# A change to a kernel

A Trainium2 kernel in Tile. Each change is traced through the code before it is run; then its result is given, and at the end why.

## The inputs

From the reference program:

~~~python
D_MODEL = 1024
BATCH = 1
SEQ = 512
DEPTH = 1
N_HEADS = 8
HEAD_DIM = 64
N_KV = 2
GQA = N_HEADS // N_KV
CMP_BLOCK = 32
CMP_STRIDE = 16
SLC_BLOCK = 64
N_SLC = 16
WINDOW = 512
Q_BLOCK = 128
SLC_Q_BLOCK = 64
FORCE_SCORE = 1e4
SCALE = 1.0 / math.sqrt(HEAD_DIM)
CONV_WIDTH = D_MODEL
CONV_K = 3
D_FF = 4 * D_MODEL
EPS = 1e-6
NEG_INF = -1e30
QW = N_HEADS * HEAD_DIM
KVW = N_KV * HEAD_DIM
SPLITS = (QW, KVW, KVW, KVW, KVW, KVW, KVW, 3 * N_HEADS,
          CONV_WIDTH, CONV_WIDTH, CONV_WIDTH, D_MODEL, D_MODEL)
PROJ_WIDTH = sum(SPLITS)
SPLIT_POINTS = tuple(int(v) for v in np.cumsum(SPLITS)[:-1])
kernel_name = "hybrid_nsa_shortconv_gated_block"
_drawn_inputs = setup_inputs
def setup_inputs(seed: int = 0) -> dict:
    key = jax.random.key(seed)
    ks = jax.random.split(key, 16)
    nrm = jax.random.normal
    L = DEPTH
    return {
        "x": nrm(ks[0], (BATCH, SEQ, D_MODEL), jnp.float32),
        "norm1_g": 1.0 + 0.1 * nrm(ks[1], (L, D_MODEL), jnp.float32),
        "w_in": nrm(ks[2], (L, D_MODEL, PROJ_WIDTH), jnp.float32) * D_MODEL ** -0.5,
        "q_norm_g": 1.0 + 0.1 * nrm(ks[3], (L, HEAD_DIM), jnp.float32),
        "k_norm_g": 1.0 + 0.1 * nrm(ks[4], (L, 3, HEAD_DIM), jnp.float32),
        "cmp_pos_k": 0.1 * nrm(ks[5], (L, CMP_BLOCK, HEAD_DIM), jnp.float32),
        "cmp_pos_v": 0.1 * nrm(ks[6], (L, CMP_BLOCK, HEAD_DIM), jnp.float32),
        "w_cmp_k": nrm(ks[7], (L, CMP_BLOCK * HEAD_DIM, HEAD_DIM), jnp.float32) * (CMP_BLOCK * HEAD_DIM) ** -0.5,
        "w_cmp_v": nrm(ks[8], (L, CMP_BLOCK * HEAD_DIM, HEAD_DIM), jnp.float32) * (CMP_BLOCK * HEAD_DIM) ** -0.5,
        "conv_w": nrm(ks[9], (L, CONV_K, CONV_WIDTH), jnp.float32) * CONV_K ** -0.5,
        "w_branch_a": nrm(ks[10], (L, QW, D_MODEL), jnp.float32) * QW ** -0.5,
        "w_branch_b": nrm(ks[11], (L, CONV_WIDTH, D_MODEL), jnp.float32) * CONV_WIDTH ** -0.5,
        "w_out": nrm(ks[12], (L, D_MODEL, D_MODEL), jnp.float32) * D_MODEL ** -0.5,
        "norm2_g": 1.0 + 0.1 * nrm(ks[13], (L, D_MODEL), jnp.float32),
        "w_up": nrm(ks[14], (L, D_MODEL, D_FF), jnp.float32) * D_MODEL ** -0.5,
        "w_down": nrm(ks[15], (L, D_FF, D_MODEL), jnp.float32) * D_FF ** -0.5,
    }
def setup_inputs(seed=0):
    import zlib
    import numpy as np
    out = dict(_drawn_inputs(seed))
    spreads = {}
    factors = {'q_norm_g': 3.747, 'k_norm_g': 4.887, 'cmp_pos_k': 8.0}
    for name, (base, spread) in spreads.items():
        noise = np.random.default_rng([zlib.crc32(name.encode()), seed]).standard_normal(out[name].shape)
        drawn = base * np.exp(spread * noise) if base else spread * noise
        out[name] = __import__('jax').numpy.asarray(drawn.astype(out[name].dtype))
    for name, factor in factors.items():
        out[name] = (out[name] * factor).astype(out[name].dtype)
    return out
~~~

## The kernel

This version passes the check below.

~~~python
from contextlib import ExitStack
import concourse.bass as bass
import concourse.tile as tile
from concourse import mybir
F32 = mybir.dt.float32
F32R = mybir.dt.float32r
AF = mybir.ActivationFunctionType
ALU = mybir.AluOpType
AX = mybir.AxisListType
PSUM = bass.MemoryType.PSUM
P = 128
S = 512
DM = 1024
NH = 8
HD = 64
NT = S // P
NKO = DM // P
NFF = 4 * DM // P
EPS = 1e-6
NEG = -1.0e30
WMAX = 1024
Q0, KC0, VC0, KS0, VS0, KW0, VW0, G0 = 0, 512, 640, 768, 896, 1024, 1152, 1280
CB0, CC0, CX0, GA0, GB0 = 1304, 2328, 3352, 4376, 5400
C_POSK, C_POSV, C_GQ, C_GK, C_CW = 0, 16, 32, 33, 36
C_QS, C_SL, C_ID, C_DD, C_DC, C_MK = 60, 68, 76, 204, 716, 844
C_ALL = 972
class Weights:
    def __init__(self, nc, raw, hl, flat, sizes):
        self.nc, self.raw, self.hl, self.flat = nc, raw, hl, flat
        self.sizes = sizes
        self.offs = [0]
        for n in sizes:
            self.offs.append(self.offs[-1] + P * n)
        self.loaded = {}
        self.parts = {}
        self.nl = 0
        self.step = 0
        self.ns = 0
    def load_to(self, i):
        while self.nl <= min(i, len(self.sizes) - 1):
            k, n = self.nl, self.sizes[self.nl]
            t = self.raw.tile([P, WMAX], F32, name="w_raw", tag="w_raw")
            src = self.flat[self.offs[k] : self.offs[k] + P * n].rearrange("(p n) -> p n", p=P)
            self.nc.sync.dma_start(t[:, :n], src)
            self.loaded[k] = t
            self.nl += 1
    def split_step(self):
        nc, k = self.nc, self.ns
        if k >= len(self.sizes):
            return
        n = self.sizes[k]
        if self.step == 0:
            self.load_to(k)
            hi = self.hl.tile([P, WMAX], F32R, name="w_hi", tag="w_hi")
            lo = self.hl.tile([P, WMAX], F32R, name="w_lo", tag="w_lo")
            self.parts[k] = (hi, lo)
        hi, lo = self.parts[k]
        t = self.loaded[k]
        v = slice(0, n // 2) if self.step < 2 else slice(n // 2, n)
        if self.step % 2 == 0:
            nc.scalar.activation(hi[:, v], t[:, v], AF.Copy)
        else:
            nc.vector.tensor_tensor(lo[:, v], t[:, v], hi[:, v].bitcast(F32), ALU.subtract)
        self.step = (self.step + 1) % 4
        if self.step == 0:
            self.loaded.pop(k)
            self.ns += 1
            self.load_to(self.ns + 2)
    def split_to(self, i):
        while self.ns <= min(i, len(self.sizes) - 1):
            self.split_step()
    def get(self, i):
        self.split_to(i)
        return self.parts[i]
def layer(tc, flat, sizes, x, cst, wck, wcv, g1, g2, out):
    nc = tc.nc
    top = ExitStack()
    def pool(name, bufs=1, psum=False, side=None):
        kw = dict(name=name, bufs=bufs, reuse_waits="tile")
        if psum:
            kw["space"] = PSUM
        if side:
            kw["side"] = side
        es = ExitStack()
        p = es.enter_context(tc.tile_pool(**kw))
        return p, es.close
    top.enter_context(tc.manual_schedule())
    cp, close_cp = pool("cp")
    wraw, close_wraw = pool("wraw", 3)
    whl, close_whl = pool("whl", 4)
    xtp, close_xtp = pool("xtp")
    qkv, close_qkv = pool("qkv")
    sp, close_sp = pool("sp", side="right")
    pre, close_pre = pool("pre")
    ps_t, close_ps_t = pool("ps_t", 2, psum=True, side="left")
    ps_tr, close_ps_tr = pool("ps_tr", 2, psum=True, side="left")
    ps_acc, close_ps_acc = pool("ps_acc0", 4, psum=True, side="left")
    W = Weights(nc, wraw, whl, flat, sizes)
    xs = [sp.tile([P, DM], F32, name=f"x{c}") for c in range(NT)]
    g1b = sp.tile([P, DM], F32, name="g1b")
    cs = cp.tile([P, C_ALL], F32, name="cs")
    warm = cp.tile([P, 1], F32, name="warm")
    nc.vector.memset(warm, 1.0)
    nc.scalar.activation(warm, warm, AF.Sqrt)
    def load_x(c):
        nc.sync.dma_start(xs[c], x[c * P : (c + 1) * P, :])
    for b in range(2):
        nc.sync.dma_start(xs[0][:, b * 512 : b * 512 + 512], x[0:P, b * 512 : b * 512 + 512])
    nc.sync.dma_start(g1b, g1.partition_broadcast(P))
    nc.scalar.dma_start(cs[:, C_ID : C_ID + P], cst[:, C_ID : C_ID + P])
    W.load_to(1)
    load_x(1)
    W.load_to(2)
    wck_t = pre.tile([P, 16, HD], F32, name="wck_t")
    wcv_t = pre.tile([P, 16, HD], F32, name="wcv_t")
    ident = cs[:, C_ID : C_ID + P]
    junk = sp.tile([P, DM], F32, name="junk")
    st1 = cp.tile([P, NT], F32, name="st1")
    xh = xtp.tile([P, NKO, S], F32R, name="xh")
    xl = xtp.tile([P, NKO, S], F32R, name="xl")
    def rms_scale(dst, ss, n):
        nc.vector.tensor_scalar(dst, ss, 1.0 / n, EPS, op0=ALU.mult, op1=ALU.add)
        nc.scalar.activation(dst, dst, AF.Sqrt)
        nc.vector.reciprocal(dst, dst)
    def norm_chunk(c):
        ss = st1[:, c : c + 1]
        if c == 0:
            nc.scalar.activation(junk[:, :512], xs[c][:, :512], AF.Square, accum_out=ss)
            nc.vector.tensor_tensor_reduce(
                junk[:, 512:], xs[c][:, 512:], xs[c][:, 512:], 1.0, 0.0,
                op0=ALU.mult, op1=ALU.add, accum_out=warm,
            )
            nc.vector.tensor_tensor(ss, ss, warm, ALU.add)
        else:
            nc.scalar.activation(junk, xs[c], AF.Square, accum_out=ss)
        rms_scale(ss, ss, DM)
        for b in range(2):
            v = slice(b * 512, b * 512 + 512)
            nc.vector.scalar_tensor_tensor(
                xs[c][:, v], xs[c][:, v], ss, g1b[:, v], op0=ALU.mult, op1=ALU.mult
            )
    def transpose_chunk(psp, src, hi, lo, c):
        for kk in range(2):
            pt = psp.tile([P, 4, P], F32, name="ptr", tag="tr")
            for k in range(4):
                ko = 4 * kk + k
                nc.tensor.transpose(pt[:, k, :], src[:, ko * P : (ko + 1) * P], ident)
            h = hi[:, 4 * kk : 4 * kk + 4, c * P : (c + 1) * P]
            nc.scalar.activation(h, pt, AF.Copy)
            nc.vector.tensor_tensor(
                lo[:, 4 * kk : 4 * kk + 4, c * P : (c + 1) * P], pt, h.bitcast(F32), ALU.subtract
            )
    def mm3(ps, a, b, start, stop):
        nc.tensor.matmul(ps, a[0], b[0], start=start, stop=False)
        nc.tensor.matmul(ps, a[0], b[1], start=False, stop=False)
        nc.tensor.matmul(ps, a[1], b[0], start=False, stop=stop)
    q_sb = pre.tile([P, NT, 512], F32, name="q_sb")
    q_ss = cp.tile([P, NT, NH], F32, name="q_ss")
    sq = pre.tile([P, 512], F32, name="sq")
    norm_chunk(0)
    W.split_to(0)
    transpose_chunk(ps_tr, xs[0], xh, xl, 0)
    load_x(2)
    load_x(3)
    nc.sync.dma_start(cs[:, :C_ID], cst[:, :C_ID])
    nc.sync.dma_start(cs[:, C_ID + P :], cst[:, C_ID + P :])
    nc.sync.dma_start(wck_t, wck.rearrange("p (l e) -> p l e", e=HD))
    nc.sync.dma_start(wcv_t, wcv.rearrange("p (l e) -> p l e", e=HD))
    W.split_to(1)
    norm_chunk(1)
    W.split_to(3)
    def xpart(ko, c):
        t = slice(c * P, (c + 1) * P)
        return xh[:, ko, t], xl[:, ko, t]
    for c in range(NT):
        ps = ps_acc.tile([P, 512], F32, name="acc", tag="acc")
        for kp in range(4):
            hi, lo = W.get(kp)
            for k in range(2):
                ko = 2 * kp + k
                w = slice(k * 512, (k + 1) * 512)
                mm3(ps, xpart(ko, c), (hi[:, w], lo[:, w]), ko == 0, ko == NKO - 1)
            if kp == 1 and c + 1 < NT:
                transpose_chunk(ps_tr, xs[c + 1], xh, xl, c + 1)
                if c + 2 < NT:
                    norm_chunk(c + 2)
            if c == NT - 1 and kp < 3:
                W.split_to(4 + kp)
        nc.scalar.activation(q_sb[:, c, :], ps, AF.Copy)
        nc.scalar.activation(sq, ps, AF.Square)
        nc.vector.tensor_reduce(
            q_ss[:, c, :], sq.rearrange("p (h d) -> p h d", d=HD), AX.X, ALU.add
        )
    rms_scale(q_ss, q_ss, HD)
    for c in range(NT):
        v = q_sb[:, c, :].rearrange("p (h d) -> p h d", d=HD)
        (nc.gpsimd if c % 2 else nc.vector).tensor_tensor(
            v, v, q_ss[:, c, :].unsqueeze(2).to_broadcast([P, NH, HD]), ALU.mult
        )
    close_sp()
    zp, close_zp = pool("zp", side="right")
    cvp, close_cvp = pool("cvp", 2, side="right")
    items = []
    pos = [0]
    due = []
    def later(k, fn):
        due.append((pos[0] + k, fn))
    def slot():
        pos[0] += 1
        for d in [d for d in due if d[0] <= pos[0]]:
            due.remove(d)
            d[1]()
        if items and items[0][0] <= pos[0]:
            items.pop(0)[1]()
    def drain():
        while items or due:
            slot()
    def tile_t(ci, rhs, nko, psp, tag="acc"):
        ps = psp.tile([P, S], F32, name="acc", tag=tag)
        tile_t_into(ps, ci, rhs, nko)
        return ps
    def tile_t_into(ps, ci, rhs, nko, n0=0, n1=S, ahead=2):
        hi, lo = W.get(ci)
        for ko in range(nko):
            w = slice(ko * P, (ko + 1) * P)
            mm3(
                ps[:, n0:n1],
                (hi[:, w], lo[:, w]),
                (rhs[0][:, ko, n0:n1], rhs[1][:, ko, n0:n1]),
                ko == 0,
                ko == nko - 1,
            )
            if W.ns <= ci + ahead and ko % 2 == 0:
                W.split_step()
            slot()
        W.split_to(ci + ahead)
    KAB = {}
    for nm in ("ka", "kb", "va", "vb"):
        KAB[nm] = pre.tile([P, 8, 2, 32], F32, name=nm)
        if nm[1] == "b":
            nc.gpsimd.memset(KAB[nm][:, :, :, 31:32], 0.0)
    def cmp_rows(ps, nm, cpos):
        k = 0
        for half, ab in enumerate("ab"):
            dst = KAB[nm + ab]
            n = 32 - half
            for g in range(2):
                for par in range(2):
                    o = slice(par * HD, (par + 1) * HD)
                    src = ps[g * HD : (g + 1) * HD, :].rearrange(
                        "d (c l two) -> d two l c", two=2, l=8
                    )[:, par, :, half:]
                    pp = cs[o, cpos + 8 * half : cpos + 8 * half + 8]
                    k += 1
                    later(k // 2, lambda d=dst[o, :, g, 0:n], src=src, pp=pp, n=n: nc.vector.tensor_tensor(
                        d, src, pp.unsqueeze(2).to_broadcast([HD, 8, n]), ALU.add
                    ))
    ci = 4
    ps = tile_t(ci, (xh, xl), NKO, ps_t)
    ci += 1
    cmp_rows(ps, "k", C_POSK)
    kn = pre.tile([P, NT, 4, 2, HD], F32, name="kn")
    k_ss = cp.tile([P, NT, 4], F32, name="k_ss")
    gates = cp.tile([P, NT, 24], F32, name="gates")
    V = qkv.tile([P, NT, 4, 2, HD], F32R, name="V")
    KS1 = [qkv.tile([P, S], F32R, name=f"KS1_{i}") for i in range(4)]
    KS2 = [qkv.tile([P, S], F32R, name=f"KS2_{i}") for i in range(4)]
    QS = [qkv.tile([P, S], F32R, name=f"QS_{h}") for h in range(NH)]
    gq8 = cp.tile([P, NH], F32, name="gq8")
    nc.vector.tensor_scalar(
        gq8, cs[:, C_QS : C_QS + NH], cs[:, C_GQ : C_GQ + 1], None, op0=ALU.mult
    )
    def q_item(hp):
        pt = ps_tr.tile([P, 4, P], F32, name="ptr", tag="tr")
        for c in range(NT):
            nc.tensor.transpose(pt[:, c, :], q_sb[:, c, hp * P : (hp + 1) * P], ident)
        flat_pt = pt.rearrange("p c t -> p (c t)")
        for e in range(2):
            h = 2 * hp + e
            a, b = slice(e * HD, (e + 1) * HD), slice((1 - e) * HD, (2 - e) * HD)
            sc = gq8[a, h : h + 1]
            nc.scalar.activation(QS[h][a, :], flat_pt[a, :], AF.Copy, scale=sc)
            nc.vector.scalar_tensor_tensor(
                QS[h][b, :], flat_pt[a, :], sc, QS[h][a, :].bitcast(F32),
                op0=ALU.mult, op1=ALU.subtract,
            )
    def k_item(i):
        pt = ps_tr.tile([P, 4, P], F32, name="ptr", tag="tr")
        for c in range(NT):
            nc.tensor.transpose(
                pt[:, c, :], kn[:, c, i, :, :].rearrange("p a d -> p (a d)"), ident
            )
        flat_pt = pt.rearrange("p c t -> p (c t)")
        sc = cs[:, C_GK + 1 + i // 2 : C_GK + 2 + i // 2]
        nc.scalar.activation(KS1[i], flat_pt, AF.Copy, scale=sc)
        nc.vector.scalar_tensor_tensor(
            KS2[i], flat_pt, sc, KS1[i].bitcast(F32), op0=ALU.mult, op1=ALU.subtract
        )
    kcn = cp.tile([64, 2, HD], F32, name="kcn")
    vcn = cp.tile([64, 2, HD], F32R, name="vcn")
    kc_ss = cp.tile([64, 1], F32, name="kc_ss")
    KC = qkv.tile([P, 2, 2, 32], F32R, name="KC")
    VC = qkv.tile([P, 2, 2, HD], F32R, name="VC")
    def compress(ps, nm, w):
        for l in range(16):
            src = KAB[nm + "ab"[l // 8]][:, l % 8, :, :].rearrange("p g c -> p (g c)")
            nc.tensor.matmul(ps, src, w[:, l, :], start=(l == 0), stop=(l == 15))
    def cmp_k():
        ps = ps_tr.tile([P, S], F32, name="ptr", tag="tr")
        compress(ps[:64, :HD], "k", wck_t)
        nc.scalar.activation(kcn[:, 0, :], ps[:64, :HD], AF.Square, accum_out=kc_ss)
        rms_scale(kc_ss, kc_ss, HD)
        for a in range(2):
            nc.vector.tensor_scalar(kcn[:, a, :], ps[:64, :HD], kc_ss, None, op0=ALU.mult)
    def cmp_v():
        ps = ps_tr.tile([P, S], F32, name="ptr", tag="tr")
        compress(ps[:64, :HD], "v", wcv_t)
        nc.scalar.activation(vcn[:, 0, :], ps[:64, :HD], AF.Copy)
        nc.vector.tensor_tensor(
            vcn[:, 1, :], ps[:64, :HD], vcn[:, 0, :].bitcast(F32), ALU.subtract
        )
        for g in range(2):
            for r in range(4):
                dst = VC[32 * r : 32 * r + 32, g, :, :]
                src = vcn[32 * g : 32 * g + 32, :, :].bitcast(F32)
                if r % 2:
                    nc.vector.tensor_copy(dst, src)
                else:
                    nc.scalar.activation(dst, src, AF.Copy)
    def cmp_kt():
        pt = ps_tr.tile([P, 4, P], F32, name="ptr", tag="tr")
        nc.tensor.transpose(pt[:, 0, :64], kcn.rearrange("p a d -> p (a d)"), ident[:64, :64])
        sc = cs[:, C_GK : C_GK + 1]
        src = pt[:, 0, :64].rearrange("p (g c) -> p g c", g=2)
        nc.scalar.activation(KC[:, :, 0, :], src, AF.Copy, scale=sc)
        nc.vector.scalar_tensor_tensor(
            KC[:, :, 1, :], src, sc, KC[:, :, 0, :].bitcast(F32), op0=ALU.mult, op1=ALU.subtract
        )
    def kv_gemm(ci):
        acc = [ps_acc.tile([P, 512], F32, name="acc", tag="acc") for _ in range(NT)]
        for kp in range(4):
            hi, lo = W.get(ci + kp)
            W.split_to(ci + kp + 2)
            for k in range(2):
                ko = 2 * kp + k
                w = slice(k * 268, (k + 1) * 268)
                for c in range(NT):
                    mm3(acc[c][:, :268], xpart(ko, c), (hi[:, w], lo[:, w]), ko == 0, ko == NKO - 1)
                slot()
        return acc
    p0 = pos[0]
    for hp in range(4):
        items.append((p0 + 1 + 2 * hp, lambda hp=hp: q_item(hp)))
    items.append((p0 + 11, cmp_k))
    items.append((p0 + 23, cmp_kt))
    acc = kv_gemm(ci)
    ci += 4
    for c in range(NT):
        kraw = acc[c][:, :256].rearrange("p (b d) -> p b d", d=HD)
        nc.scalar.activation(sq[:, :256], acc[c][:, :256], AF.Square)
        nc.scalar.activation(kn[:, c, :, 0, :], kraw, AF.Copy)
        nc.scalar.activation(gates[:, c, 0:12], acc[c][:, 256:268], AF.Copy)
        nc.vector.tensor_reduce(
            k_ss[:, c, :], sq[:, :256].rearrange("p (b d) -> p b d", d=HD), AX.X, ALU.add
        )
    rms_scale(k_ss, k_ss, HD)
    for c in range(NT):
        r = k_ss[:, c, :].unsqueeze(2).to_broadcast([P, 4, HD])
        nc.vector.tensor_tensor(kn[:, c, :, 1, :], kn[:, c, :, 0, :], r, ALU.mult)
        nc.gpsimd.tensor_tensor(kn[:, c, :, 0, :], kn[:, c, :, 0, :], r, ALU.mult)
    ps = tile_t(ci, (xh, xl), NKO, ps_t)
    ci += 1
    cmp_rows(ps, "v", C_POSV)
    kt = items.pop()
    for i in range(4):
        items.append((p0 + 16 + 2 * i, lambda i=i: k_item(i)))
    items.append(kt)
    items.append((p0 + 24, cmp_v))
    acc = kv_gemm(ci)
    ci += 4
    for c in range(NT):
        vraw = acc[c][:, :256].rearrange("p (b d) -> p b d", d=HD)
        nc.scalar.activation(gates[:, c, 12:24], acc[c][:, 256:268], AF.Copy)
        nc.scalar.activation(V[:, c, :, 0, :], vraw, AF.Copy)
        nc.vector.tensor_tensor(
            V[:, c, :, 1, :], vraw, V[:, c, :, 0, :].bitcast(F32), ALU.subtract
        )
    drain()
    close_ps_acc()
    close_pre()
    ps_sc, close_ps_sc = pool("ps_sc", 3, psum=True, side="left")
    ps_pv, close_ps_pv = pool("ps_pv", 1, psum=True, side="left")
    ap, close_ap = pool("att")
    pcs = [ap.tile([P, NH, 32], F32, name=f"pc{c}") for c in range(NT)]
    pct = [[ap.tile([P, S], F32R, name=f"pct{g}{i}") for i in range(2)] for g in range(2)]
    pbuf = [
        [ap.tile([P, P * (c + 1)], F32, name=f"p{b}_{c}") for c in range(NT)] for b in range(2)
    ]
    ptb = [[ap.tile([P, 1408], F32R, name=f"pt{b}{i}") for i in range(2)] for b in range(2)]
    for t in ptb[0] + ptb[1]:
        nc.gpsimd.memset(t[:, 0:P].bitcast(F32), 0.0)
    nc.scalar.activation(gates, gates, AF.Exp, scale=-1.0)
    nc.vector.tensor_scalar(gates, gates, 1.0, None, op0=ALU.add)
    nc.vector.reciprocal(gates, gates)
    cst_s = cp.tile([P, NT, NH], F32, name="cst_s")
    def cmp_scores(c):
        t = slice(c * P, (c + 1) * P)
        ps = ps_sc.tile([P, NH, 2, 32], F32, name="scc", tag="sc")
        for h in range(NH):
            g = h // 4
            nc.tensor.matmul(
                ps[:, h, :, :], QS[h][:, t], KC[:, g, :, :].rearrange("p a c -> p (a c)"),
                start=True, stop=True,
            )
        pc = pcs[c]
        s = cst_s[:, c, :]
        dc = cs[:, C_DC + 32 * c : C_DC + 32 * c + 32].unsqueeze(1).to_broadcast([P, NH, 32])
        mk = cs[:, C_MK + 32 * c : C_MK + 32 * c + 32].unsqueeze(1).to_broadcast([P, NH, 32])
        sl = cs[:, C_SL : C_SL + NH].unsqueeze(2).to_broadcast([P, NH, 32])
        sb = s.unsqueeze(2).to_broadcast([P, NH, 32])
        nc.vector.tensor_tensor(pc, ps[:, :, 0, :], dc, ALU.add)
        nc.vector.tensor_tensor(pc, ps[:, :, 1, :], pc, ALU.add)
        nc.vector.tensor_reduce(s, pc, AX.X, ALU.max)
        nc.gpsimd.tensor_tensor(pc, pc, sb, ALU.subtract)
        nc.gpsimd.tensor_tensor(pc, pc, sl, ALU.mult)
        def second():
            nc.scalar.activation(pc, pc, AF.Exp)
            nc.gpsimd.tensor_tensor(pc, pc, mk, ALU.mult)
        def third():
            nc.vector.tensor_reduce(s, pc, AX.X, ALU.add)
            nc.vector.tensor_scalar(s, s, 1.0e-30, None, op0=ALU.max)
            nc.vector.reciprocal(s, s)
            nc.vector.tensor_tensor(s, s, gates[:, c, 0:NH], ALU.mult)
            nc.gpsimd.tensor_tensor(pc, pc, sb, ALU.mult)
        later(3, second)
        later(6, third)
    def cmp_pt(g):
        pt = ps_tr.tile([P, 4, P], F32, name="ptr", tag="tr")
        for c in range(NT):
            nc.tensor.transpose(
                pt[:, c, :], pcs[c][:, 4 * g : 4 * g + 4, :].rearrange("p r c -> p (r c)"), ident
            )
        flat_pt = pt.rearrange("p c t -> p (c t)")
        hi, lo = pct[g]
        nc.scalar.activation(hi, flat_pt, AF.Copy)
        nc.vector.tensor_tensor(lo, flat_pt, hi.bitcast(F32), ALU.subtract)
    units = [(h, br) for h in range(NH) for br in range(2)]
    nst = cp.tile([P, 2, 2, NT], F32, name="nst")
    oT = zp.tile([P, 4, S], F32, name="oT")
    pv_now = [None]
    def u_scores(u, c):
        h, br = units[u]
        i = br * 2 + h // 4
        p = pbuf[u % 2]
        mn, sm = nst[:, u % 2, 0, :], nst[:, u % 2, 1, :]
        n = P * (c + 1)
        nn = max(n, 256)
        t = slice(c * P, (c + 1) * P)
        ps = ps_sc.tile([P, S], F32, name="sc", tag="sc")
        nc.tensor.matmul(ps[:, :nn], QS[h][:, t], KS1[i][:, :nn], start=True, stop=False)
        nc.tensor.matmul(ps[:, :nn], QS[h][:, t], KS2[i][:, :nn], start=False, stop=True)
        dd = cs[:, C_DD + S - n : C_DD + S]
        nc.vector.tensor_tensor_reduce(
            p[c], ps[:, :n], dd, -(2.0 ** -(h + 1)), 3.0e38,
            op0=ALU.add, op1=ALU.min, accum_out=mn[:, c : c + 1],
        )
        def expo():
            nc.scalar.activation(
                p[c], p[c], AF.Exp, scale=-1.0, bias=mn[:, c : c + 1], accum_out=sm[:, c : c + 1]
            )
        def norm():
            r = sm[:, c : c + 2]
            nc.vector.tensor_scalar(r, r, 1.0e-30, None, op0=ALU.max)
            nc.vector.reciprocal(r, r)
            nc.vector.tensor_tensor(r, r, gates[:, c : c + 2, (br + 1) * NH + h], ALU.mult)
            for k in (c + 1, c):
                nc.gpsimd.tensor_scalar(
                    p[k], p[k], sm[:, k : k + 1], 1.0, op0=ALU.mult, op1=ALU.mult
                )
        later(1, expo)
        if c % 2 == 0:
            later(3, norm)
    PT_AT = {3: 128, 2: 256, 1: 512, 0: 896}
    def u_trans(u, grp):
        p = pbuf[u % 2]
        pth, ptl = ptb[u % 2]
        pt = ps_tr.tile([P, S], F32, name="ptu", tag="tr")
        n = 0
        for j in grp:
            for c in range(j, NT):
                nc.tensor.transpose(pt[:, n : n + P], p[c][:, j * P : (j + 1) * P], ident)
                n += P
        at = slice(PT_AT[grp[0]], PT_AT[grp[0]] + n)
        nc.scalar.activation(pth[:, at], pt[:, :n], AF.Copy)
        later(1, lambda: nc.vector.tensor_tensor(
            ptl[:, at], pt[:, :n], pth[:, at].bitcast(F32), ALU.subtract
        ))
    def u_pv(u, js):
        h, br = units[u]
        g = h // 4
        pth, ptl = ptb[u % 2]
        if br == 0 and js[0] == 0:
            pv_now[0] = ps_pv.tile([P, S], F32, name="pv", tag="pv")
        pv = pv_now[0]
        for j in js:
            at, q0 = (0, 256) if j == 3 else (PT_AT[j], j * P)
            w = S - q0
            v = V[:, j, br * 2 + g, :, :].rearrange("p a d -> p (a d)")
            nc.tensor.matmul(
                pv[:, q0:], v, pth[:, at : at + w], start=(br == 0 and j == 0), stop=False
            )
            nc.tensor.matmul(
                pv[:HD, q0:], v[:, :HD], ptl[:, at : at + w], start=False, stop=False
            )
    def u_fin(u):
        h = units[u][0]
        g, r = h // 4, h % 4
        pv = pv_now[0]
        rr = slice(32 * r, 32 * r + 32)
        v = VC[rr, g, :, :].rearrange("p a d -> p (a d)")
        chi, clo = pct[g]
        nc.tensor.matmul(pv[:HD, :], v[:, :HD], clo[rr, :], start=False, stop=False)
        nc.tensor.matmul(pv, v, chi[rr, :], start=False, stop=True)
        up = cvp.tile([HD, S], F32, name="pv_up", tag="pv_up", bufs=1)
        nc.scalar.activation(up, pv[HD:, :], AF.Copy)
        nc.vector.tensor_tensor(
            oT[(h % 2) * HD : (h % 2 + 1) * HD, h // 2, :], pv[:HD, :], up, ALU.add
        )
    nu = len(units)
    seq = []
    for u in range(nu + 2):
        s = [lambda c=c, u=u: u_scores(u, c) for c in (3, 2, 1, 0)] if u < nu else []
        t, f = [], []
        if 1 <= u <= nu:
            t = [lambda g=g, v=u - 1: u_trans(v, g) for g in ((3, 2), (1,), (0,))]
        if u >= 2:
            f = [lambda j=j, v=u - 2: u_pv(v, j) for j in ((0, 1), (2, 3))]
            if units[u - 2][1]:
                f.append(lambda v=u - 2: u_fin(v))
        for k in range(4):
            seq += s[k : k + 1]
            if k:
                seq += t[k - 1 : k]
            if u < 2 and k % 2:
                seq.append(lambda c=2 * u + k // 2: cmp_scores(c))
        seq += f[:2]
        if u == 3:
            seq += [lambda g=g: cmp_pt(g) for g in range(2)]
        seq += f[2:]
    step = (3 * NKO * NKO - 14) / len(seq)
    items.extend((pos[0] + 5 + int(i * step), x) for i, x in enumerate(seq))
    z = zp.tile([P, NKO, S], F32, name="z")
    us = [cvp.tile([P, S + 2], F32, name=f"u{b}", bufs=1) for b in range(2)]
    for u in us:
        nc.gpsimd.memset(u[:, 0:2], 0.0)
    for j in range(NKO):
        u = us[j % 2]
        cw = [cs[:, C_CW + 3 * j + k : C_CW + 3 * j + k + 1] for k in range(3)]
        c_sb = cvp.tile([P, S], F32, name="c_sb", tag="c_sb", bufs=1)
        y = cvp.tile([P, S], F32, name="y", tag="y", bufs=1)
        ps_c = tile_t(ci, (xh, xl), NKO, ps_t)
        later(1, lambda c_sb=c_sb, ps=ps_c: nc.scalar.activation(c_sb, ps, AF.Copy))
        ps_x = tile_t(ci + 1, (xh, xl), NKO, ps_t)
        def conv_u(u=u, y=y, c_sb=c_sb, ps=ps_x, cw=cw):
            nc.vector.tensor_tensor(u[:, 2:], ps, c_sb, ALU.mult)
            nc.gpsimd.tensor_scalar(y, u[:, 2:], cw[2], 1.0, op0=ALU.mult, op1=ALU.mult)
        def conv_y(k, u=u, y=y, cw=cw):
            nc.vector.scalar_tensor_tensor(
                y, u[:, k : k + S], cw[k], y, op0=ALU.mult, op1=ALU.add
            )
        later(1, conv_u)
        later(4, lambda f=conv_y: f(1))
        later(6, lambda f=conv_y: f(0))
        ps_b = tile_t(ci + 2, (xh, xl), NKO, ps_t)
        later(1, lambda j=j, y=y, ps=ps_b: nc.vector.tensor_tensor(z[:, j, :], ps, y, ALU.mult))
        ci += 3
    drain()
    for f in (close_ps_pv, close_ps_sc, close_ap, close_cvp, close_qkv):
        f()
    bp, close_bp = pool("bp")
    zh = bp.tile([P, NKO, S], F32R, name="zh")
    zl = bp.tile([P, NKO, S], F32R, name="zl")
    oh = bp.tile([P, 4, S], F32R, name="oh")
    ol = bp.tile([P, 4, S], F32R, name="ol")
    mp, close_mp = pool("mp", side="right")
    mh = mp.tile([P, NKO, S], F32R, name="mh")
    ml = mp.tile([P, NKO, S], F32R, name="ml")
    gp, close_gp = pool("gp", 2)
    def split(hi, lo, src):
        nc.scalar.activation(hi, src, AF.Copy)
        nc.vector.tensor_tensor(lo, src, hi.bitcast(F32), ALU.subtract)
    for n in range(NKO):
        sg = []
        for i in range(2):
            ps = tile_t(ci, (xh, xl), NKO, ps_t)
            s = gp.tile([P, S], F32, name=f"sg{i}", tag=f"sg{i}")
            nc.scalar.activation(s, ps, AF.Sigmoid)
            sg.append(s)
            ci += 1
            if n == 0 and i == 0:
                for k in range(4):
                    split(oh[:, k, :], ol[:, k, :], oT[:, k, :])
            if n == 0 and i == 1:
                for k in range(NKO):
                    split(zh[:, k, :], zl[:, k, :], z[:, k, :])
        ps = tile_t(ci, (oh, ol), 4, ps_t)
        nc.vector.tensor_tensor(sg[0], ps, sg[0], ALU.mult)
        ps = tile_t(ci + 1, (zh, zl), NKO, ps_t)
        nc.vector.tensor_tensor(sg[1], ps, sg[1], ALU.mult)
        nc.vector.tensor_tensor(sg[0], sg[0], sg[1], ALU.add)
        split(mh[:, n, :], ml[:, n, :], sg[0])
        ci += 2
    for f in (close_gp, close_bp, close_xtp):
        f()
    hp_, close_hp = pool("hp")
    hh = hp_.tile([P, NKO, S], F32R, name="hh")
    hl = hp_.tile([P, NKO, S], F32R, name="hl")
    x1 = [hp_.tile([P, DM], F32, name=f"x1_{c}") for c in range(NT)]
    np_, close_np = pool("np")
    g2b = np_.tile([P, DM], F32, name="g2b")
    junk2 = np_.tile([P, 512], F32, name="junk2")
    hn = [np_.tile([P, DM], F32, name=f"hn{b}") for b in range(2)]
    st2 = cp.tile([P, NT, 2], F32, name="st2")
    for c in range(NT):
        nc.scalar.dma_start(x1[c], x[c * P : (c + 1) * P, :])
    nc.scalar.dma_start(g2b, g2.partition_broadcast(P))
    ps_acc, close_ps_acc = pool("ps_acc3", 4, psum=True, side="left")
    def part(t, ko, c):
        s = slice(c * P, (c + 1) * P)
        return t[0][:, ko, s], t[1][:, ko, s]
    def res_add(c, nh, ps):
        v = x1[c][:, nh * 512 : (nh + 1) * 512]
        nc.vector.tensor_tensor(v, ps, v, ALU.add)
        return v
    def tok_gemm(ci, act, koff, after, tok_outer):
        if not tok_outer:
            acc = [ps_acc.tile([P, 512], F32, name="acc", tag="acc") for _ in range(NT)]
            for kp in range(4):
                hi, lo = W.get(ci + kp)
                W.split_to(ci + kp + 2)
                for k in range(2):
                    ko = 2 * kp + k
                    w = slice(k * 512, (k + 1) * 512)
                    for c in range(NT):
                        mm3(acc[c], part(act, koff + ko, c), (hi[:, w], lo[:, w]),
                            ko == 0, ko == NKO - 1)
                        if ko == NKO - 1:
                            after(c, acc[c])
        else:
            for c in range(NT):
                ps = ps_acc.tile([P, 512], F32, name="acc", tag="acc")
                for kp in range(4):
                    hi, lo = W.get(ci + kp)
                    for k in range(2):
                        ko = 2 * kp + k
                        w = slice(k * 512, (k + 1) * 512)
                        mm3(ps, part(act, koff + ko, c), (hi[:, w], lo[:, w]),
                            ko == 0, ko == NKO - 1)
                    if c == NT - 1:
                        W.split_to(ci + 4 + kp)
                after(c, ps)
    def o_first(c, ps):
        v = res_add(c, 0, ps)
        nc.scalar.activation(junk2, v, AF.Square, accum_out=st2[:, c, 0:1])
    def o_second(c, ps):
        v = res_add(c, 1, ps)
        nc.scalar.activation(junk2, v, AF.Square, accum_out=st2[:, c, 1:2])
        r = st2[:, c, 0:1]
        nc.vector.tensor_tensor(r, r, st2[:, c, 1:2], ALU.add)
        rms_scale(r, r, DM)
        nc.vector.scalar_tensor_tensor(hn[c % 2], x1[c], r, g2b, op0=ALU.mult, op1=ALU.mult)
        if c > 0:
            transpose_chunk(ps_tr, hn[(c - 1) % 2], hh, hl, c - 1)
    tok_gemm(ci, (mh, ml), 0, o_first, False)
    tok_gemm(ci + 4, (mh, ml), 0, o_second, True)
    ci += 8
    close_mp()
    close_zp()
    up, close_up = pool("up", 2)
    rp, close_rp = pool("rp", 2)
    def new_act():
        return (
            up.tile([P, NKO, S], F32R, name="uh", tag="uh"),
            up.tile([P, NKO, S], F32R, name="ul", tag="ul"),
        )
    def act_evac(ps, act, f):
        r = rp.tile([P, S], F32, name="r", tag="r")
        nc.scalar.activation(r, ps, AF.Relu)
        nc.vector.scalar_tensor_tensor(r, ps, 0.0, r, op0=ALU.max, op1=ALU.mult)
        split(act[0][:, f, :], act[1][:, f, :], r)
    def up_group(ci, act, f0=0):
        for f in range(f0, 8):
            act_evac(tile_t(ci + f, (hh, hl), NKO, ps_t), act, f)
    act = new_act()
    pss = [ps_acc.tile([P, S], F32, name="acc", tag="acc") for _ in range(4)]
    for half in range(2):
        for f in range(4):
            tile_t_into(
                pss[f], ci + f, (hh, hl), NKO, n0=256 * half, n1=256 * half + 256, ahead=0
            )
            if half:
                W.split_to(ci + 4 + f)
                act_evac(pss[f], act, f)
        if half == 0:
            transpose_chunk(ps_tr, hn[(NT - 1) % 2], hh, hl, NT - 1)
    up_group(ci, act, 4)
    ci += 8
    def add_evac(nh):
        def f(c, ps):
            res_add(c, nh, ps)
        return f
    def out_evac(nh):
        def f(c, ps):
            v = res_add(c, nh, ps)
            nc.sync.dma_start(out[c * P : (c + 1) * P, nh * 512 : (nh + 1) * 512], v)
        return f
    for g in range(4):
        nxt = None
        if g < 3:
            nxt = new_act()
            up_group(ci, nxt)
            ci += 8
        for nh in range(2):
            last = g == 3
            tok_gemm(ci, act, 0, (out_evac if last else add_evac)(nh), last and nh == 1)
            ci += 4
        act = nxt
    for f in (close_rp, close_up, close_np, close_hp, close_ps_acc, close_ps_tr, close_ps_t, close_whl, close_wraw, close_cp):
        f()
    top.close()
def _chunks(w_in, w_a, w_b, w_out, w_up, w_down):
    import numpy as np
    out = []
    def add(m):
        k, n = m.shape
        out.append(np.ascontiguousarray(m.reshape(k // P, P, n).transpose(1, 0, 2)).reshape(P, -1))
    def cols(w, c0, n=P):
        return w[:, c0 : c0 + n]
    for kp in range(4):
        add(w_in[256 * kp : 256 * kp + 256, Q0 : Q0 + 512])
    for c0, a, b, g in ((KC0, KS0, KW0, G0), (VC0, VS0, VW0, G0 + 12)):
        add(cols(w_in, c0))
        m = np.concatenate([cols(w_in, a), cols(w_in, b), cols(w_in, g, 12)], axis=1)
        for kp in range(4):
            add(m[256 * kp : 256 * kp + 256])
    for j in range(NKO):
        for c0 in (CC0, CX0, CB0):
            add(cols(w_in, c0 + j * P))
    for n in range(NKO):
        add(cols(w_in, GA0 + n * P))
        add(cols(w_in, GB0 + n * P))
        add(cols(w_a, n * P))
        add(cols(w_b, n * P))
    for nh in range(2):
        for kp in range(4):
            add(w_out[256 * kp : 256 * kp + 256, 512 * nh : 512 * nh + 512])
    def up(g):
        for f in range(8):
            add(cols(w_up, (8 * g + f) * P))
    def down(g):
        for nh in range(2):
            for kp in range(4):
                r0 = g * DM + 256 * kp
                add(w_down[r0 : r0 + 256, 512 * nh : 512 * nh + 512])
    up(0)
    for g in range(4):
        if g < 3:
            up(g + 1)
        down(g)
    sizes = [a.shape[1] for a in out]
    return np.concatenate([a.reshape(-1) for a in out]), sizes
def _constants():
    import numpy as np
    f = np.float32
    h = np.arange(NH)
    qs = np.broadcast_to(2.0 ** (h - 2.0), (P, NH)).astype(f)
    sl = np.broadcast_to(2.0 ** -(h + 1.0), (P, NH)).astype(f)
    p = np.arange(P)[:, None]
    c = np.arange(S)[None, :]
    dist = p - (c - 384)
    dd = np.where(dist >= 0, -dist, NEG).astype(f)
    t = np.arange(NT)[None, :, None] * P + np.arange(P)[:, None, None]
    cb = np.arange(32)[None, None, :]
    dist = t - (cb * 16 + 31)
    ok = (dist >= 0) & (cb < 31)
    dc = np.where(ok, -dist, NEG).astype(f).reshape(P, -1)
    mk = ok.astype(f).reshape(P, -1)
    return qs, sl, np.eye(P, dtype=f), dd, dc, mk
def kernel(**inputs):
    import numpy as np
    import concourse.bacc as bacc
    from concourse.bass_utils import run_bass_kernel_spmd
    a = {k: np.asarray(v) for k, v in inputs.items()}
    flat, sizes = _chunks(
        a["w_in"][0], a["w_branch_a"][0], a["w_branch_b"][0], a["w_out"][0], a["w_up"][0], a["w_down"][0]
    )
    def pos(m):
        return m.reshape(16, 2, HD).transpose(1, 2, 0).reshape(P, 16)
    def wc(m):
        return np.ascontiguousarray(m.reshape(16, P, HD).transpose(1, 0, 2)).reshape(P, 16 * HD)
    gq = np.tile(a["q_norm_g"][0], 2).reshape(P, 1)
    gk = np.tile(a["k_norm_g"][0].T, (2, 1))
    cw = a["conv_w"][0].reshape(3, NKO, P).transpose(2, 1, 0).reshape(P, 24)
    cst = np.concatenate(
        [pos(a["cmp_pos_k"][0]), pos(a["cmp_pos_v"][0]), gq, gk, cw, *_constants()], axis=1
    )
    assert cst.shape == (P, C_ALL)
    arrays = {
        "w_flat": flat,
        "x_in": np.ascontiguousarray(a["x"][0]),
        "cst": np.ascontiguousarray(cst),
        "wck": wc(a["w_cmp_k"][0]),
        "wcv": wc(a["w_cmp_v"][0]),
        "g1": np.ascontiguousarray(a["norm1_g"][0]),
        "g2": np.ascontiguousarray(a["norm2_g"][0]),
    }
    nc = bacc.Bacc("TRN2", target_bir_lowering=False, num_devices=1)
    t = {k: nc.dram_tensor(k, v.shape, F32, kind="ExternalInput").ap() for k, v in arrays.items()}
    out = nc.dram_tensor("y_out", (S, DM), F32, kind="ExternalOutput").ap()
    with tile.TileContext(nc) as tc:
        layer(tc, t["w_flat"], sizes, t["x_in"], t["cst"], t["wck"], t["wcv"], t["g1"], t["g2"], out)
    r = run_bass_kernel_spmd(nc, [arrays], core_ids=[0])
    return r.results[0]["y_out"].reshape(1, S, DM)
~~~

## The check

Each version is built for the chip and then run in the instruction-level simulator with its race detector on. The run must end, and the outputs must be finite and agree with the reference within bounds. A version can fail by a data race, a semaphore race, a deadlock, NaN or inf, wrong values, a read of memory that it has not written, or a refusal by the build. The simulator fills memory that was never written with NaN and refuses most reads of bytes that still belong to an earlier tile. Tile gives a tile its slot at its first write; tiles of one tag take their slots in the order in which the code first writes them, while other ready work may be reordered; a deadlock over slots is found when the kernel is built.

## Change 1, to the kernel above

~~~diff
--- before.py
+++ after.py
@@ -22,8 +22,8 @@
 Q0, KC0, VC0, KS0, VS0, KW0, VW0, G0 = 0, 512, 640, 768, 896, 1024, 1152, 1280
 CB0, CC0, CX0, GA0, GB0 = 1304, 2328, 3352, 4376, 5400
 C_POSK, C_POSV, C_GQ, C_GK, C_CW = 0, 16, 32, 33, 36
-C_QS, C_SL, C_ID, C_DD, C_DC, C_MK = 60, 68, 76, 204, 716, 844
-C_ALL = 972
+C_QS, C_SL, C_ID, C_DD, C_DR, C_DC, C_MK = 60, 68, 76, 204, 716, 1228, 1356
+C_ALL = 1484
 class Weights:
     def __init__(self, nc, raw, hl, flat, sizes):
         self.nc, self.raw, self.hl, self.flat = nc, raw, hl, flat
@@ -263,8 +263,8 @@
     k_ss = cp.tile([P, NT, 4], F32, name="k_ss")
     gates = cp.tile([P, NT, 24], F32, name="gates")
     V = qkv.tile([P, NT, 4, 2, HD], F32R, name="V")
-    KS1 = [qkv.tile([P, S], F32R, name=f"KS1_{i}") for i in range(4)]
-    KS2 = [qkv.tile([P, S], F32R, name=f"KS2_{i}") for i in range(4)]
+    KS1 = [qkv.tile([P, 2 * S], F32R, name=f"KS1_{i}") for i in range(2)]
+    KS2 = [qkv.tile([P, 2 * S], F32R, name=f"KS2_{i}") for i in range(2)]
     QS = [qkv.tile([P, S], F32R, name=f"QS_{h}") for h in range(NH)]
     gq8 = cp.tile([P, NH], F32, name="gq8")
     nc.vector.tensor_scalar(
@@ -285,16 +285,20 @@
                 op0=ALU.mult, op1=ALU.subtract,
             )
     def k_item(i):
+        br, g = i // 2, i % 2
         pt = ps_tr.tile([P, 4, P], F32, name="ptr", tag="tr")
         for c in range(NT):
             nc.tensor.transpose(
-                pt[:, c, :], kn[:, c, i, :, :].rearrange("p a d -> p (a d)"), ident
+                pt[:, c if br else NT - 1 - c, :],
+                kn[:, c, i, :, :].rearrange("p a d -> p (a d)"),
+                ident,
             )
         flat_pt = pt.rearrange("p c t -> p (c t)")
-        sc = cs[:, C_GK + 1 + i // 2 : C_GK + 2 + i // 2]
-        nc.scalar.activation(KS1[i], flat_pt, AF.Copy, scale=sc)
+        sc = cs[:, C_GK + 1 + br : C_GK + 2 + br]
+        k1, k2 = (t[g][:, br * S : (br + 1) * S] for t in (KS1, KS2))
+        nc.scalar.activation(k1, flat_pt, AF.Copy, scale=sc)
         nc.vector.scalar_tensor_tensor(
-            KS2[i], flat_pt, sc, KS1[i].bitcast(F32), op0=ALU.mult, op1=ALU.subtract
+            k2, flat_pt, sc, k1.bitcast(F32), op0=ALU.mult, op1=ALU.subtract
         )
     kcn = cp.tile([64, 2, HD], F32, name="kcn")
     vcn = cp.tile([64, 2, HD], F32R, name="vcn")
@@ -394,8 +398,11 @@
     pcs = [ap.tile([P, NH, 32], F32, name=f"pc{c}") for c in range(NT)]
     pct = [[ap.tile([P, S], F32R, name=f"pct{g}{i}") for i in range(2)] for g in range(2)]
     pbuf = [
-        [ap.tile([P, P * (c + 1)], F32, name=f"p{b}_{c}") for c in range(NT)] for b in range(2)
+        [ap.tile([P, P * (c + 1)], F32, name=f"p{b}_{c}") for c in range(1, NT)] for b in range(2)
     ]
+    p0buf = [ap.tile([P, P], F32, name=f"p0_{b}") for b in range(4)]
+    def p_of(u, c):
+        return pbuf[u % 2][c - 1] if c else p0buf[u % 4]
     ptb = [[ap.tile([P, 1408], F32R, name=f"pt{b}{i}") for i in range(2)] for b in range(2)]
     for t in ptb[0] + ptb[1]:
         nc.gpsimd.memset(t[:, 0:P].bitcast(F32), 0.0)
@@ -445,50 +452,59 @@
         nc.scalar.activation(hi, flat_pt, AF.Copy)
         nc.vector.tensor_tensor(lo, flat_pt, hi.bitcast(F32), ALU.subtract)
     units = [(h, br) for h in range(NH) for br in range(2)]
-    nst = cp.tile([P, 2, 2, NT], F32, name="nst")
+    nst = cp.tile([P, 4, 2, NT], F32, name="nst")
     oT = zp.tile([P, 4, S], F32, name="oT")
     pv_now = [None]
     def u_scores(u, c):
         h, br = units[u]
-        i = br * 2 + h // 4
-        p = pbuf[u % 2]
-        mn, sm = nst[:, u % 2, 0, :], nst[:, u % 2, 1, :]
         n = P * (c + 1)
-        nn = max(n, 256)
+        a, b = (S - n, S + P) if c == 0 else (S, S + n) if br else (S - n, S)
         t = slice(c * P, (c + 1) * P)
         ps = ps_sc.tile([P, S], F32, name="sc", tag="sc")
-        nc.tensor.matmul(ps[:, :nn], QS[h][:, t], KS1[i][:, :nn], start=True, stop=False)
-        nc.tensor.matmul(ps[:, :nn], QS[h][:, t], KS2[i][:, :nn], start=False, stop=True)
-        dd = cs[:, C_DD + S - n : C_DD + S]
-        nc.vector.tensor_tensor_reduce(
-            p[c], ps[:, :n], dd, -(2.0 ** -(h + 1)), 3.0e38,
-            op0=ALU.add, op1=ALU.min, accum_out=mn[:, c : c + 1],
-        )
-        def expo():
-            nc.scalar.activation(
-                p[c], p[c], AF.Exp, scale=-1.0, bias=mn[:, c : c + 1], accum_out=sm[:, c : c + 1]
-            )
-        def norm():
-            r = sm[:, c : c + 2]
+        for k, ks in enumerate((KS1, KS2)):
+            nc.tensor.matmul(
+                ps[:, : b - a], QS[h][:, t], ks[h // 4][:, a:b], start=k == 0, stop=k == 1
+            )
+        def soft(v, src):
+            p = p_of(v, c)
+            mn, sm = (nst[:, v % 4, k, c : c + 1] for k in range(2))
+            dd = C_DD + S - n if c == 0 or units[v][1] else C_DR
+            nc.vector.tensor_tensor_reduce(
+                p, src, cs[:, dd : dd + n], -(2.0 ** -(h + 1)), 3.0e38,
+                op0=ALU.add, op1=ALU.min, accum_out=mn,
+            )
+            later(1, lambda: nc.scalar.activation(
+                p, p, AF.Exp, scale=-1.0, bias=mn, accum_out=sm
+            ))
+        if c == 0:
+            for k in range(2):
+                soft(u + k, ps[:, k * P : (k + 1) * P])
+        else:
+            soft(u, ps[:, :n])
+        def norm(c0):
+            r = nst[:, u % 4, 1, c0 : c0 + 2]
             nc.vector.tensor_scalar(r, r, 1.0e-30, None, op0=ALU.max)
             nc.vector.reciprocal(r, r)
-            nc.vector.tensor_tensor(r, r, gates[:, c : c + 2, (br + 1) * NH + h], ALU.mult)
-            for k in (c + 1, c):
+            nc.vector.tensor_tensor(r, r, gates[:, c0 : c0 + 2, (br + 1) * NH + h], ALU.mult)
+            for k in (c0 + 1, c0):
                 nc.gpsimd.tensor_scalar(
-                    p[k], p[k], sm[:, k : k + 1], 1.0, op0=ALU.mult, op1=ALU.mult
+                    p_of(u, k), p_of(u, k), nst[:, u % 4, 1, k : k + 1], 1.0,
+                    op0=ALU.mult, op1=ALU.mult,
                 )
-        later(1, expo)
-        if c % 2 == 0:
-            later(3, norm)
+        if c == 2 or c == br:
+            later(3, lambda: norm(2 if c == 2 else 0))
     PT_AT = {3: 128, 2: 256, 1: 512, 0: 896}
     def u_trans(u, grp):
-        p = pbuf[u % 2]
+        br = units[u][1]
         pth, ptl = ptb[u % 2]
         pt = ps_tr.tile([P, S], F32, name="ptu", tag="tr")
         n = 0
         for j in grp:
             for c in range(j, NT):
-                nc.tensor.transpose(pt[:, n : n + P], p[c][:, j * P : (j + 1) * P], ident)
+                k = j if br else c - j
+                nc.tensor.transpose(
+                    pt[:, n : n + P], p_of(u, c)[:, k * P : (k + 1) * P], ident
+                )
                 n += P
         at = slice(PT_AT[grp[0]], PT_AT[grp[0]] + n)
         nc.scalar.activation(pth[:, at], pt[:, :n], AF.Copy)
@@ -529,7 +545,7 @@
     nu = len(units)
     seq = []
     for u in range(nu + 2):
-        s = [lambda c=c, u=u: u_scores(u, c) for c in (3, 2, 1, 0)] if u < nu else []
+        s = [lambda c=c, u=u: u_scores(u, c) for c in (3, 2, 1, 0)[: 4 - u % 2]] if u < nu else []
         t, f = [], []
         if 1 <= u <= nu:
             t = [lambda g=g, v=u - 1: u_trans(v, g) for g in ((3, 2), (1,), (0,))]
@@ -628,11 +644,11 @@
     def part(t, ko, c):
         s = slice(c * P, (c + 1) * P)
         return t[0][:, ko, s], t[1][:, ko, s]
-    def res_add(c, nh, ps):
-        v = x1[c][:, nh * 512 : (nh + 1) * 512]
+    def res_add(c, nh, ps, o=0, n=512):
+        v = x1[c][:, nh * 512 + o : nh * 512 + o + n]
         nc.vector.tensor_tensor(v, ps, v, ALU.add)
         return v
-    def tok_gemm(ci, act, koff, after, tok_outer):
+    def tok_gemm(ci, act, after, tok_outer, last=False):
         if not tok_outer:
             acc = [ps_acc.tile([P, 512], F32, name="acc", tag="acc") for _ in range(NT)]
             for kp in range(4):
@@ -642,23 +658,29 @@
                     ko = 2 * kp + k
                     w = slice(k * 512, (k + 1) * 512)
                     for c in range(NT):
-                        mm3(acc[c], part(act, koff + ko, c), (hi[:, w], lo[:, w]),
+                        mm3(acc[c], part(act, ko, c), (hi[:, w], lo[:, w]),
                             ko == 0, ko == NKO - 1)
                         if ko == NKO - 1:
                             after(c, acc[c])
         else:
             for c in range(NT):
-                ps = ps_acc.tile([P, 512], F32, name="acc", tag="acc")
-                for kp in range(4):
-                    hi, lo = W.get(ci + kp)
-                    for k in range(2):
-                        ko = 2 * kp + k
-                        w = slice(k * 512, (k + 1) * 512)
-                        mm3(ps, part(act, koff + ko, c), (hi[:, w], lo[:, w]),
-                            ko == 0, ko == NKO - 1)
-                    if c == NT - 1:
-                        W.split_to(ci + 4 + kp)
-                after(c, ps)
+                parts = 2 if last and c == NT - 1 else 1
+                for b in range(parts):
+                    n = 512 // parts
+                    ps = ps_acc.tile([P, 512], F32, name="acc", tag="acc")
+                    for kp in range(4):
+                        hi, lo = W.get(ci + kp)
+                        for k in range(2):
+                            ko = 2 * kp + k
+                            w = slice(k * 512 + b * n, k * 512 + (b + 1) * n)
+                            mm3(ps[:, :n], part(act, ko, c), (hi[:, w], lo[:, w]),
+                                ko == 0, ko == NKO - 1)
+                        if c == NT - 1:
+                            W.split_to(ci + 4 + kp)
+                    if parts == 1:
+                        after(c, ps)
+                    else:
+                        after(c, ps[:, :n], b * n, n)
     def o_first(c, ps):
         v = res_add(c, 0, ps)
         nc.scalar.activation(junk2, v, AF.Square, accum_out=st2[:, c, 0:1])
@@ -671,8 +693,8 @@
         nc.vector.scalar_tensor_tensor(hn[c % 2], x1[c], r, g2b, op0=ALU.mult, op1=ALU.mult)
         if c > 0:
             transpose_chunk(ps_tr, hn[(c - 1) % 2], hh, hl, c - 1)
-    tok_gemm(ci, (mh, ml), 0, o_first, False)
-    tok_gemm(ci + 4, (mh, ml), 0, o_second, True)
+    tok_gemm(ci, (mh, ml), o_first, False)
+    tok_gemm(ci + 4, (mh, ml), o_second, True)
     ci += 8
     close_mp()
     close_zp()
@@ -710,9 +732,10 @@
             res_add(c, nh, ps)
         return f
     def out_evac(nh):
-        def f(c, ps):
-            v = res_add(c, nh, ps)
-            nc.sync.dma_start(out[c * P : (c + 1) * P, nh * 512 : (nh + 1) * 512], v)
+        def f(c, ps, o=0, n=512):
+            v = res_add(c, nh, ps, o, n)
+            o += nh * 512
+            nc.sync.dma_start(out[c * P : (c + 1) * P, o : o + n], v)
         return f
     for g in range(4):
         nxt = None
@@ -722,7 +745,9 @@
             ci += 8
         for nh in range(2):
             last = g == 3
-            tok_gemm(ci, act, 0, (out_evac if last else add_evac)(nh), last and nh == 1)
+            tok_gemm(
+                ci, act, (out_evac if last else add_evac)(nh), last and nh == 1, last and nh == 1
+            )
             ci += 4
         act = nxt
     for f in (close_rp, close_up, close_np, close_hp, close_ps_acc, close_ps_tr, close_ps_t, close_whl, close_wraw, close_cp):
@@ -779,13 +804,15 @@
     c = np.arange(S)[None, :]
     dist = p - (c - 384)
     dd = np.where(dist >= 0, -dist, NEG).astype(f)
+    dist = p - c % P + c // P * P
+    dr = np.where(dist >= 0, -dist, NEG).astype(f)
     t = np.arange(NT)[None, :, None] * P + np.arange(P)[:, None, None]
     cb = np.arange(32)[None, None, :]
     dist = t - (cb * 16 + 31)
     ok = (dist >= 0) & (cb < 31)
     dc = np.where(ok, -dist, NEG).astype(f).reshape(P, -1)
     mk = ok.astype(f).reshape(P, -1)
-    return qs, sl, np.eye(P, dtype=f), dd, dc, mk
+    return qs, sl, np.eye(P, dtype=f), dd, dr, dc, mk
 def kernel(**inputs):
     import numpy as np
     import concourse.bacc as bacc
~~~

### Trace

1. The hunks in order.
 - Constants: `C_DR` is inserted at 716, `C_DC` and `C_MK` move, `C_ALL` becomes 1484.
 - `KS1`/`KS2`: four [P,512] tiles each become two [P,1024] tiles each.
 - `k_item`: writes halves of those tiles, with br 0 chunks in reverse order.
 - `pbuf` keeps c=1..3; a new list `p0buf` of four [P,128] tiles and `p_of` serve c=0. Both lists are in pool `att`, bufs=1.
 - `nst` has four unit slots. `u_scores`, `u_trans` and `seq` handle c=0 of both branches in one matmul pair.
 - `res_add`, `tok_gemm`, `out_evac`: the last output block is done in two 256-column parts.
 - `_constants` adds `dr`.

2. Constant layout. The columns are 16+16+1+3+24=60, then 8, 8, 128, 512 (dd), 512 (dr), 128, 128. The starts are 60, 68, 76, 204, 716, 1228, 1356, with the end at 1484. The return order `dd, dr, dc, mk` matches. `cs[:, C_ID + P :]` loads every new column before use.

3. Key layout. For i=0, br=0, g=0, the transposes of c=0..3 go to blocks 3,2,1,0, and `k1` is columns 0:512. For i=3, br=1, g=1, the order is natural and the columns are 512:1024. In `u_scores` with br=0, c=2: n=384, a=128, b=512, so blocks 0,1,2 hold chunks 2,1,0. `dr` block k has distance p-col+128k, which fits chunk c-k. With br=1, c=2: 512:896 with dd from column 128, distance p-(col-256), correct. With c=0: 384:640 holds chunk 0 of br 0, then chunk 0 of br 1, and both use dd+384. `u_trans` reads block c-j for br 0, which is chunk j. The values agree.

4. Does a norm run before its sums? Even u: c=0 sets norm(0) three slots later, after both `later(1)` exponentials. Odd u: c=0 was summed one round earlier, and c=1 (`c == br`) sets norm(0). Steady order for u=4 is s3,s2,t0,s1,t1,s0,t2,f0,f1, and for u=5 s3,s2,t0,s1,t1,t2,f0,f1,f2. The first transposes that need p[1] or p[0] come at least six items later, and `slot()` pops at most one item per slot after the due list. In the last round, u=15 set its norm before round 16. `p0buf[(u+1) % 4]` and `nst` slot (u+1)%4 were last read for unit u-3, by round u-2. By intended indexing this closes.

5. Slot count of `seq`: 150 items, step 178/150=1.19, last near slot 183 of 192. `drain()` takes any rest.

6. PSUM: 2+2+3+1=8 banks as before. The c=0 tile has two VectorE readers in the same item, one 256-column matmul pair, within one bank.

7. Last `tok_gemm`. The chunks number 4+5+5+24+32+8+64=142; the final call has ci=138, so 138..141 are the last. With b=0, `W.split_to(ci + 4 + kp)` is clamped to 141 and takes no new `whl` slot, so b=1 still finds all four parts live. The slices k*512+256b are right, `res_add` and the store use the same offset, and `o_first`, `o_second` and `add_evac` never receive four arguments.

8. Space in the attention phase, bytes per partition: cp about 7952, wraw 12288, whl 32768, xtp 32768, qkv 42496, zp 24576, cvp about 10304. att: pcs 4096, pct 8192, pbuf 9216, p0 2048, ptb 22528, total 46080. The sum is 209232. The Trainium skill's SBUF page leaves about 208 KiB after the descriptor scratch, so it fits by about 3.6 KB even with separate slots for everything.

9. Names of the new tiles. The old list is `name=f"p{b}_{c}") for c in range(1, NT)]` for b in 0,1: p0_1, p0_2, p0_3, p1_1, p1_2, p1_3. The new list is `name=f"p0_{b}") for b in range(4)`: p0_0, p0_1, p0_2, p0_3. Three names coincide: p0_1, p0_2, p0_3. Both lists come from `ap`, with bufs=1 and no `tag`.

10. Does an equal name share a slot? In this pool, tiles of one tag share the pool's `bufs` slots, and the tag defaults to the tile's name. The code agrees that names separate slots: `QS_{h}` are eight simultaneously live tiles in a bufs=1 pool, held apart only by distinct names, while loop tiles such as "w_raw" share by tag. So `pbuf[0][0]` ([P,256]) and `p0buf[1]` ([P,128]) contend for one slot sized 1024 bytes. Likewise `pbuf[0][1]` with `p0buf[2]`, and `pbuf[0][2]` with `p0buf[3]`. This sharing also lowers the sum of step 8, so space stays closed.

11. First trips. u=0 writes c=3 (`pbuf[0][2]`, tag p0_3), c=2 (p0_2), c=1 (`pbuf[0][0]`, tag p0_1). Each takes the single slot of its tag. Then c=0 runs `soft(0)` into p0_0, free, and `soft(1)` into `p0buf[1]`, tag p0_1. That first write needs the slot held by `pbuf[0][0]`.

12. When is `pbuf[0][0]` released? A release depends on all accessors of the tile. This one tile object is made once and used by every even unit: `soft` at u=2,4,...,14 writes it, and `u_trans(14, ...)` reads it in round 15. Under `manual_schedule` the write of `soft(1)` precedes all of those on VectorE. It waits for accesses queued behind it on its own engine, for example the u=2, c=1 `tensor_tensor_reduce`. The u=0 c=1 uses, including norm(0) and `u_trans(0, (1,))`, also come later in code order. The wait cannot be met.

13. Could reordering escape? Even with free order, `u_trans(1, ...)` must read `p0buf[1]` between u=0 and later units, because `pth`/`ptl` and the shared pv accumulation tie units 1 and 2 into sequence. `p0buf[1]` is itself reused at u=4, 8, 12, interleaved with `pbuf[0][0]`. No order finishes one tile before the other starts. Only a default tag that ignored equal names would save it.

14. Weighing. The arithmetic, masks, norm timing, space and output split all close. The fault met first is the name collision at p0_1 in unit 0: one slot, two long-lived interleaved tiles, a slot deadlock that the build should find. It is certain on every schedule if the tag follows the name. The remaining doubt is how the builder treats a repeated name with no explicit tag. The forecast is a deadlock.

Verdict before the run: it deadlocks (chance of passing: 22 in 100).

### Result

The version deadlocked.

~~~text
DeadlockException: Deadlock detected!
Tile w_raw_1106 (needed by I-1107, InstDMACopy from kernel.py::44) is waiting for a slot of tag 'w_raw' (without tag= or offset=, a tile's tag is its name) of pool 'wraw' (bufs=3); all of that tag's slots are held by w_raw_802, w_raw_841, w_raw_997.
Tile p0_1_936 (needed by I-1039, InstCustomDveAnt from kernel.py::472) is waiting for a slot of tag 'p0_1' (without tag= or offset=, a tile's tag is its name) of pool 'att' (bufs=1); all of that tag's slots are held by p0_1_929.
Tile sc_1089 (needed by I-1090, InstMatmult from kernel.py::465) is waiting for a slot of tag 'sc' (without tag= or offset=, a tile's tag is its name) of pool 'ps_sc' (bufs=3); all of that tag's slots are held by sc_1035, sc_1073, scc_1047.
If the tiles on a line above must be live at the same time, raise bufs= for their tag or give some of them another tag.
  line 847, in kernel: with tile.TileContext(nc) as tc:
~~~

## Trying a fix

Steps 9 to 12 found it: `p0_1_936` is `p0buf[1]`, and the holder `p0_1_929` is `pbuf[0][0]`, sharing the one slot of tag 'p0_1' in pool 'att'. A repair can name `p0buf` apart from `pbuf`, which also separates p0_2 and p0_3.

~~~diff
--- before.py
+++ after.py
@@ -401,5 +401,5 @@
         [ap.tile([P, P * (c + 1)], F32, name=f"p{b}_{c}") for c in range(1, NT)] for b in range(2)
     ]
-    p0buf = [ap.tile([P, P], F32, name=f"p0_{b}") for b in range(4)]
+    p0buf = [ap.tile([P, P], F32, name=f"pfirst_{b}") for b in range(4)]
     def p_of(u, c):
         return pbuf[u % 2][c - 1] if c else p0buf[u % 4]
~~~

The ten probability tiles then have ten names, so none waits for a tile that later units still use, and the 'w_raw' and 'sc' waits should go with it. The three added slots bring 'att' to 46080 bytes and the phase to about 209 thousand, within about 208 KiB. The remaining risk is an ordering or value fault that the build never reached; the key blocks, masks and norm timing hold on recount. Chance of passing: 90 in 100.

The patched version passed the check.

The pass confirms that equal names alone caused the deadlock and that the phase fits with ten separate tiles. It does not measure how much room is left, and the patched version was not run on a chip. The patch cures the fault: it adds no order and gives up no part of the change, only three more slots of 512 bytes per partition. Distinct `tag=` values on `p0buf`, or renaming `pbuf`, would serve as well.

## Why change 1 failed

The deciding rule is in the message: without `tag=` or `offset=`, "a tile's tag is its name". In a pool with bufs=1, such tiles of equal name that pass no `bufs=` of their own therefore get one slot, however many Python lists hold them. Before the change all eight names came from one pattern over distinct (b, c) pairs, so no two score buffers shared a tag. The lines on `sc` and `w_raw` were consequences: both waits went with the rename.

On a chip. The build stops while the instructions are being ordered, so no program exists and nothing reaches a chip.

The trace in hindsight. Steps 9 to 12 decided it, and the message confirms tag, pool, holder and waiter.

Step 13 is false where it says "the shared pv accumulation tie units 1 and 2": `u_pv` takes a new pv tile at br 0, so units 0 and 1 share one accumulation, and units 2 and 3 the next. `ptb[u % 2]` does not join 1 and 2 either. With free order, the single slot of pool 'ps_pv', which the new pv tile must wait for, would put unit 2's accumulation after unit 1's. The interleaving of writes shown there is still right.

Step 12 is too wide where it puts "The u=0 c=1 uses" later than `soft(1)`: the write and the exponential of that tile come before it. `norm(0)`, `u_trans(0, (1,))` and the later even units do come after it, which is enough to hold the slot.

Step 12 also rested on an unprinted meaning of `manual_schedule`, and step 10 on the default tag; the result settles the latter.

To carry over. When a change adds tiles with generated names and neither `tag=` nor `offset=` to a pool, write out every new and old name of that pool. Equal names share one tag's `bufs` slots, and the build deadlocks when more of those tiles must be live at once than there are slots.
